# A change to a kernel

A Trainium2 kernel in raw Bass. Each change is traced through the code before it is run; then its result is given, and at the end why.

## The inputs

From the reference program:

~~~python
D_MODEL = 1024
BATCH = 1
SEQ = 128
DEPTH = 2
DEC_BATCH = 1
DEC_SEQ = 512
PAST_LEN = 128
GRID_W = 64
H_A = 4
D_A = 64
H_B = 4
D_B = 128
CONV_K = 5
CHUNK = 64
H_C = 4
D_C = 128
WIN_R = 8
WIN_C = 16
N_EXPERTS = 16
D_EXPERT = 1024
EC_FACTOR = 2
Q_BLOCK = 128
ROPE_BASE = 10000.0
EPS = 1e-6
NEG = -1e30
W_A = H_A * 2 * D_A
W_B = H_B * D_B
W_C = H_C * D_C
SPLIT_SIZES = (W_A, W_A, W_A,
               W_B, W_B, W_B, W_B,
               2 * H_B, 2 * H_B,
               W_C, W_C, W_C,
               D_MODEL, D_MODEL, D_MODEL)
D_IN = 3 * W_A + 4 * W_B + 4 * H_B + 3 * W_C + 3 * D_MODEL
kernel_name = 'hybrid_diffusion_prefix_trunk_step'
_drawn_inputs = setup_inputs
def setup_inputs(seed: int = 0) -> dict:
    key = jax.random.key(seed)
    keys = iter(jax.random.split(key, 40))
    def nrm(shape, scale):
        return jax.random.normal(next(keys), shape, jnp.float32) * scale
    D = D_MODEL
    dt = jnp.exp(jax.random.uniform(next(keys), (DEPTH, 2, H_B), jnp.float32, math.log(1e-3), math.log(1e-1)))
    return {
        'x_prompt': nrm((BATCH, SEQ, D), 1.0),
        'x_sample': nrm((DEC_BATCH, DEC_SEQ, D), 1.0),
        'c': nrm((DEC_BATCH, D), 1.0),
        'cache_diff_k': nrm((DEC_BATCH, DEPTH, PAST_LEN, H_A, 2 * D_A), 1.0),
        'cache_diff_v': nrm((DEC_BATCH, DEPTH, PAST_LEN, H_A, 2 * D_A), 1.0),
        'cache_na_k': nrm((DEC_BATCH, DEPTH, PAST_LEN, H_C, D_C), 1.0),
        'cache_na_v': nrm((DEC_BATCH, DEPTH, PAST_LEN, H_C, D_C), 1.0),
        'state_delta': nrm((DEC_BATCH, DEPTH, 2, H_B, D_B, D_B), 0.1),
        'c_ctx': nrm((D,), 1.0),
        'w_ada': nrm((DEPTH, D, 6 * D), 0.5 * D ** -0.5),
        'b_ada': nrm((DEPTH, 6 * D), 0.02),
        'g_norm1': 1.0 + nrm((DEPTH, D), 0.02),
        'g_norm2': 1.0 + nrm((DEPTH, D), 0.02),
        'w_in': nrm((DEPTH, D, D_IN), D ** -0.5),
        'conv_w': nrm((DEPTH, CONV_K, 3 * W_B), CONV_K ** -0.5),
        'a_log': jnp.log(jax.random.uniform(next(keys), (DEPTH, 2, H_B), jnp.float32, 1.0, 16.0)),
        'dt_bias': jnp.log(jnp.expm1(dt)),
        'g_onorm': 1.0 + nrm((DEPTH, D_B), 0.02),
        'lam_qk': nrm((DEPTH, 4, D_A), 0.1),
        'g_subln': 1.0 + nrm((DEPTH, 2 * D_A), 0.02),
        'rpb': nrm((DEPTH, H_C, 2 * WIN_R - 1, 2 * WIN_C - 1), 0.1),
        'w_br_a': nrm((DEPTH, W_A, D), W_A ** -0.5),
        'w_br_b': nrm((DEPTH, W_B, D), W_B ** -0.5),
        'w_br_c': nrm((DEPTH, W_C, D), W_C ** -0.5),
        'w_out': nrm((DEPTH, D, D), D ** -0.5),
        'w_router': nrm((DEPTH, D, N_EXPERTS), D ** -0.5),
        'w_e_gate': nrm((DEPTH, N_EXPERTS, D, D_EXPERT), D ** -0.5),
        'w_e_up': nrm((DEPTH, N_EXPERTS, D, D_EXPERT), D ** -0.5),
        'w_e_down': nrm((DEPTH, N_EXPERTS, D_EXPERT, D), D_EXPERT ** -0.5),
        'g_final': 1.0 + nrm((D,), 0.02),
    }
def setup_inputs(seed=0):
    import zlib
    import numpy as np
    out = dict(_drawn_inputs(seed))
    spreads = {}
    factors = {'cache_na_k': 3.719,
     'cache_na_v': 3.182,
     'state_delta': 3.342,
     'g_norm2': 6.615,
     'g_onorm': 8.0,
     'g_subln': 8.0,
     'rpb': 64.0,
     'g_final': 8.555}
    for name, (base, spread) in spreads.items():
        noise = np.random.default_rng([zlib.crc32(name.encode()), seed]).standard_normal(out[name].shape)
        drawn = base * np.exp(spread * noise) if base else spread * noise
        out[name] = __import__('jax').numpy.asarray(drawn.astype(out[name].dtype))
    for name, factor in factors.items():
        out[name] = (out[name] * factor).astype(out[name].dtype)
    return out
~~~

## The kernel

This version passes the check below. Parts that the changes do not touch are left out, as marked.

~~~python
import math
from contextlib import ExitStack
import numpy as np
import concourse.bass as bass
from concourse import mybir
F32 = mybir.dt.float32
ALU = mybir.AluOpType
ACT = mybir.ActivationFunctionType
AX = mybir.AxisListType.X
P = 128
D = 1024
KD = D // P
DEPTH = 2
TS, TP = 512, 128
T = TS + TP
NT = T // P
NTS = TS // P
H = 4
BR = H * P
# ... lines 20 to 36 left out
V_BADA, V_G1, V_G2, V_CONV, V_GO, V_GS = 0, 48, 56, 64, 124, 125
V_ROWS = 126
# ... lines 39 to 91 left out
def constants():
# ... lines 93 to 119 left out
    put("pm64", (np.arange(P) % SLS)[:, None])
    put("pm32", (np.arange(P) % SLOTP)[:, None])
    put("eps", np.full((P, 1), EPS))
    return c
# ... lines 124 to 131 stand in the diff
        self.nc, self.ctx = nc, ctx
    def __missing__(self, name):
        self[name] = self.ctx.enter_context(self.nc.semaphore(name))
        return self[name]
class Chain:
    def __init__(self, eng, sem):
        self.eng, self.sem, self.n = eng, sem, 0
    def mark(self, ins):
        ins.then_inc(self.sem, 1)
        self.n += 1
    def wait(self):
        self.eng.wait_ge(self.sem, self.n)
    def link(self, ins):
        self.mark(ins)
        self.wait()
def build(nc, A, O):
    with ExitStack() as ctx:
        sig = Signals(nc, ctx)
        def sb(name, words):
            return ctx.enter_context(nc.sbuf_tensor(name, [P, words], F32))
# ... lines 152 to 154 left out
        cst = sb("cst", CSTW)
        ones = sb("ones", P)
        vcol = sb("vcol", V_ROWS)
        vrow = sb("vrow", P)
        ccol = sb("ccol", 24)
        mod = sb("mod", 96)[:, :].rearrange("p (m g) -> p m g", g=2)
        amod = sb("amod", 32)[:, :].rearrange("p (n k g) -> p n k g", n=2, k=KD)
        small = sb("small", 528)
        al, dtb = small[:, 0:8], small[:, 8:16]
        lq = small[:, 16:272]
# ... lines 165 to 170 stand in the diff
            return cst[:, o:o + w]
        ident = C("ident")
        def at(off, shape):
            n = int(np.prod(shape))
            v = arena[:, off:off + n]
            if len(shape) == 2:
                v = v.rearrange("p (a b) -> p a b", a=shape[0])
            if len(shape) == 3:
                v = v.rearrange("p (a b c) -> p a b c", a=shape[0], b=shape[1])
            return v
        obT, oaT, ocT = at(0, (H, T)), at(2560, (H, T)), at(5120, (H, T))
        cT = [at(2560 + 2560 * i, (H, T)) for i in range(3)]
        ktok, vtok = at(10240, (NT, BR)), at(12800, (NT, BR))
        otok = at(7680, (NT, BR))
# ... lines 185 to 188 left out
        sqb, rt = at(NS, (2, T)), at(NS + 2 * T, (2, T))
        (gE, gL, gA, gLT, gAT, gD, gDT, gD2, gD2T, gD4, gD4T, gX, c32, c64, c128, gVB, gKB, gKD) = [
            at(17408 + 512 * i, (H, P)) for i in range(18)]
        aQ, aK, aV = at(7680, (H, T)), at(10240, (H, T)), at(12800, (NT, BR))
# ... lines 193 to 205 stand in the diff
        xtmp, xtmpp = at(0, (2, TS)), at(2 * TS, (H, TP))
        XE = at(0, (NE, KD, SL))
        h2tok = at(15872, (NT, D))
        oneh = at(20992, (NTS, NE * SLS))
# ... lines 210 to 229 left out
        ps = [ctx.enter_context(nc.psum_tensor(f"unit{i}", [P, 512], F32)) for i in range(2)]
        W = [ctx.enter_context(nc.psum_tensor(f"work{i}", [P, 512], F32)) for i in range(6)]
# ... lines 232 to 234 left out
        def h4(ap):
            return ap[:, :].rearrange("p (h c) -> p h c", h=H)
        def tile_t(t):
            return slice(t * P, (t + 1) * P)
        GRP = ((0, slice(0, TS)), (1, slice(TS, T)))
        nega = sc[:, 0:8]
        gg = sc[:, 8:48].rearrange("p (t c) -> p t c", t=NT)
        beta = sc[:, 48:88].rearrange("p (t c) -> p t c", t=NT)
        gt1_, gt2_ = sc[:, 88:128].rearrange("p (t c) -> p t c", t=NT), sc[:, 128:168].rearrange("p (t c) -> p t c", t=NT)
# ... lines 244 to 251 stand in the diff
        block = ctx.enter_context(nc.Block())
        @block.sync
        def _(sp):
# ... lines 255 to 280 left out
        def _(pool):
# ... lines 282 to 286 left out
            for l in range(DEPTH):
                if l:
                    pool.wait_ge(sig["x_added"], l * 20)
                rows = [(V_BADA, 48, A["b_ada"][l].rearrange("(m p) -> m p", p=P)),
# ... lines 291 to 326 left out
                for h in range(H):
                    for qt in range(NTS):
                        m = l * H * NTS + n
                        b = bmt[:, n % 2, :]
                        if n >= 2:
                            pool.wait_ge(sig["bias_used"], m - 1)
                        for rr in range(P // GRID_W):
# ... lines 334 to 336 left out
                            pool.dma_start(b[rr * GRID_W:(rr + 1) * GRID_W, :]
                                           .rearrange("p (i w) -> p i w", i=GROWS), src)\
                                .then_inc(sig[f"bias{n % 2}_loaded"], 16)
# ... lines 340 to 347 left out
        def _(pe):
            mm = nc.tensor.matmul
            tr = nc.tensor.transpose
# ... lines 351 to 416 left out
            for l in range(DEPTH):
# ... lines 418 to 454 left out
                for i, (d, t) in enumerate(GROUPS):
# ... lines 456 to 508 left out
                    for s, cm in enumerate((c32, c64, c128)):
                        m = 3 * n + s
                        pe.wait_ge(sig["s_ready"], m + 1)
# ... lines 512 to 544 left out
                for h in range(H):
# ... lines 546 to 549 left out
                    tr(W[1][:, 0:TP], otok[:, NTS, tile_t(h)], ident).then_inc(sig["o_turned"], 1)
                for br in range(2):
# ... lines 552 to 564 left out
                    nb = 2 * l + br
                    pe.wait_ge(sig["cache_loaded"], 64 * (l + 1))
                    for h in range(H):
                        tr(W[3][:, tile_t(h)], ctok[br][:, h, :], ident)
                    pe.wait_ge(sig["unit_emptied"], unit_no(l, names[1], 0, 5))
                    for h in range(H):
                        last = tr(W[4][:, tile_t(h)], aK[:, h, TS:T], ident)
                    last.then_inc(sig["keys_turned"], 1)
                    pe.wait_ge(sig["keys_ready"], nb + 1)
                    pe.wait_ge(sig["new_k_copied"], nb + 1)
# ... lines 575 to 630 stand in the diff
                    project(l, "wo", half, merged,
                            wait=(lambda k: (sig["merged_ready"], 30 * (l + 1))) if half == 0 else None)
                norm_sums(2 * l + 1)
                pe.wait_ge(sig["h_ready"], (2 * l + 2) * KD)
# ... lines 635 to 650 left out
                tr(W[4][0:NE, 0:TP], aff[:, NTS, :], ident).then_inc(sig["aff_turned"], 1)
# ... lines 652 to 757 left out
        def _(act):
            a_ = nc.scalar.activation
            ch = Chain(act, sig["act_chain"])
            eps = C("eps")
# ... lines 762 to 802 left out
            for l in range(DEPTH):
# ... lines 804 to 828 left out
                a_(nega, al, ACT.Exp).then_inc(sig["decay_rate"], 1)
                act.wait_ge(sig["dt_abs"], l + 1)
                ch.link(a_(gt2_, gt2_, ACT.Exp, scale=-1.0))
                a_(gt2_, gt2_, ACT.Ln, bias=1.0).then_inc(sig["dt_log"], 1)
                a_(beta, beta, ACT.Sigmoid)\
                    .then_inc(sig["beta_ready"], 1)
                for j in range(2 * H):
# ... lines 836 to 840 left out
                    a_(sqb[:, j % 2, :], cT[j // H][:, j % H, :], ACT.Square).then_inc(sig["qk_squared"], 1)
# ... lines 842 to 853 left out
                a_(rt[:, 1, TS:T], W[3][:, 0:TP], ACT.Sqrt, bias=eps).then_inc(sig["qk_rooted"], 1)
                for t in range(NT):
                    act.wait_ge(sig["kv_turned"], NT * l + t + 1)
                    a_(ktok[:, t, :], W[0][:, :], ACT.Copy).then_inc(sig["ktok_ready"], 1)
                for i, (d, t) in enumerate(GROUPS):
                    n = NG * l + i
                    act.wait_ge(sig["gdiff_ready"], n + 1)
                    a_(gE, gE, ACT.Exp, scale=-1.0).then_inc(sig["decay_ready"], 1)
                    a_(eg, gcum, ACT.Exp)
                    a_(egl, glast, ACT.Exp)
                    a_(kds, gdif, ACT.Exp).then_inc(sig["decays_ready"], 1)
                    act.wait_ge(sig["la_turned"], n + 1)
                    a_(gLT, h4(W[0]), ACT.Copy).then_inc(sig["lt_ready"], 1)
                    a_(gAT, h4(W[3]), ACT.Copy).then_inc(sig["at_ready"], 1)
                    act.wait_ge(sig["d2_computed"], n + 1)
                    a_(gD2, h4(W[1]), ACT.Copy).then_inc(sig["d2_ready"], 1)
                    act.wait_ge(sig["d4_computed"], n + 1)
                    a_(gD4, h4(W[1]), ACT.Copy).then_inc(sig["d4_ready"], 1)
                    act.wait_ge(sig["d8_computed"], n + 1)
                    a_(gD2T, h4(W[1]), ACT.Copy).then_inc(sig["d8t_ready"], 1)
                    act.wait_ge(sig["x3_turned"], n + 1)
                    a_(gD, h4(W[1]), ACT.Copy).then_inc(sig["s0_ready"], 1)
                    for s in range(3):
                        act.wait_ge(sig["ct_computed"], 3 * n + s + 1)
                        a_(gD2, h4(W[2]), ACT.Copy).then_inc(sig["y_ready"], 1)
                    act.wait_ge(sig["w_computed"], n + 1)
                    a_(gDT, h4(W[1]), ACT.Copy, scale=-1.0).then_inc(sig["w_ready"], 1)
                    act.wait_ge(sig["vnew_computed"], n + 1)
                    a_(gD4, h4(W[0]), ACT.Copy).then_inc(sig["vnew_ready"], 1)
# ... lines 883 to 887 left out
                a_(orms, orms, ACT.Sqrt, bias=eps, scale=1.0 / P).then_inc(sig["o_rooted"], 1)
                act.wait_ge(sig["delta_turned"], H * (l + 1))
                act.wait_ge(sig["state_stored"], 32 * (l + 1))
                act.wait_ge(sig["lam_dots"], l + 1)
                a_(lam4[:, 2:4], lam4[:, 0:2], ACT.Exp).then_inc(sig["lam_exp"], 1)
                for br in range(2):
# ... lines 894 to 900 stand in the diff
                        copy_unit(unit_no(l, names[0], 0, 1 + h), aQ[:, h, 0:TS])
                    ada(l, 8 if br == 0 else 11)
                    copy_context(unit_no(l, names[1]), aK[:, :, TS:T])
                    for h in range(H):
                        copy_unit(unit_no(l, names[1], 0, 1 + h), aK[:, h, 0:TS])
                    if br == 0:
                        ada(l, 9)
                    for t in range(NT):
                        copy_unit(unit_no(l, names[2], 0, t), aV[:, t, :])
# ... lines 910 to 912 left out
                    act.dma_start(O["new_diff_v" if br == 0 else "new_na_v"][0, l].rearrange("t h d -> t (h d)"),
                                  aV[:, NTS, :]).then_inc(sig["new_v_stored"], 16)
                    act.wait_ge(sig["keys_turned"], nb + 1)
                    a_(ckT, h4(W[3]), ACT.Copy).then_inc(sig["keys_ready"], 1)
                    if nb:
                        act.wait_ge(sig["new_k_stored"], 16 * nb)
                    a_(ktp, W[4][:, :], ACT.Copy).then_inc(sig["new_k_copied"], 1)
# ... lines 920 to 958 stand in the diff
                    for half in range(2):
                        g = 2 * b + half
                        if g:
# ... lines 962 to 965 left out
                        copy_context(unit_no(l, "br" + s, half), brsp)
# ... lines 967 to 971 left out
                def gate_units(name, i, j, half, v, gbase):
# ... lines 973 to 976 left out
                    for k in range(4):
                        last = a_(xtmpp[:, k, :], bank[:, tile_t(k)], ACT.Copy,
                                  scale=mod[:, gbase + 4 * half + k, 1:2])
                    emptied(last)
                    for k in range(4):
                        if k >= 2:
                            act.wait_ge(sig["x_added"], v + k)
                        emptied(a_(xtmp[:, k % 2, :], unit(n + 1 + k)[:, :], ACT.Copy,
                                   scale=mod[:, gbase + 4 * half + k, 0:1]))
# ... lines 986 to 989 left out
                for half in range(2 * NT):
# ... lines 991 to 994 left out
                    if half == 1:
                        act.wait_ge(sig["logits_shifted"], l + 1)
                        a_(aff, affs, ACT.Exp).then_inc(sig["logits_exp"], 1)
# ... lines 998 to 1008 left out
                def gate_hidden(e, half):
# ... lines 1010 to 1013 left out
                    a_(hgate[0:SL, half, :], ps[q % 2][0:SL, :], ACT.Silu).then_inc(sig["even_emptied"], 1)
                def copy_turned(e, half):
# ... lines 1016 to 1018 left out
                    a_(hidT[:, e % 2, 4 * half:4 * half + 4, :],
                       W[half][:, 0:4 * SL].rearrange("p (m s) -> p m s", m=4), ACT.Copy).then_inc(sig["hidT_ready"], 1)
                def copy_down(e):
# ... lines 1022 to 1026 left out
                    a_(YP[r:r + SLP, e // 4, 0:512], ps[q % 2][SLS:SL, :], ACT.Copy).then_inc(sig["even_emptied"], 1)
# ... lines 1028 to 1057 left out
        def _(dve):
            v_ = nc.vector
            ch = Chain(dve, sig["vec_chain"])
            TT, TSC, STT = v_.tensor_tensor, v_.tensor_scalar, v_.scalar_tensor_tensor
            def cols4(x, w=P):
                return x.unsqueeze(2).to_broadcast([P, H, w])
# ... lines 1064 to 1076 left out
            for l in range(DEPTH):
                lam0 = 0.8 - 0.6 * math.exp(-0.3 * l)
# ... lines 1079 to 1092 left out
                ch.wait()
# ... lines 1094 to 1112 left out
                STT(gt2_, gt1_, -1.0, gt1_, ALU.mult, ALU.max).then_inc(sig["dt_abs"], 1)
# ... lines 1114 to 1131 left out
                for i, (d, t) in enumerate(GROUPS):
# ... lines 1133 to 1152 left out
                    TT(gA, gA, h4(W[2]), ALU.mult).then_inc(sig["la_ready"], 1)
                    dve.wait_ge(sig["decays_ready"], n + 1)
                    ch.wait()
# ... lines 1156 to 1162 left out
                    v_.tensor_copy(gD2T, h4(W[2])).then_inc(sig["d2t_ready"], 1)
# ... lines 1164 to 1166 left out
                    TT(gX, gX, h4(W[4]), ALU.add).then_inc(sig["x1_ready"], 1)
                    ch.mark(TT(c32, gLT, heads(C("m32")), ALU.mult))
                    dve.wait_ge(sig["x1_ready"], n + 1)
                    dve.wait_ge(sig["d8_computed"], n + 1)
                    TT(gX, gX, h4(W[2]), ALU.add).then_inc(sig["x2_ready"], 1)
                    ch.mark(TT(c64, gLT, heads(C("m64")), ALU.mult))
                    dve.wait_ge(sig["x2_ready"], n + 1)
                    dve.wait_ge(sig["x3_computed"], n + 1)
                    TT(gX, gX, h4(W[4]), ALU.add).then_inc(sig["x3_ready"], 1)
# ... lines 1176 to 1182 stand in the diff
                            ch.mark(TT(gX, gX, h4(W[1]), ALU.subtract))
                            TT(gD, gD, h4(W[4]), ALU.subtract).then_inc(sig["s_ready"], 1)
                            ch.wait()
                            dve.wait_ge(sig["s_ready"], 3 * n + s + 2)
                        else:
                            TT(gD, gD, h4(W[4]), ALU.subtract).then_inc(sig["inverse_ready"], 1)
                    dve.wait_ge(sig["qs_computed"], n + 1)
                    ch.link(TT(gL, h4(W[2]), cols4(eg), ALU.mult))
# ... lines 1191 to 1200 left out
                    ch.wait()
# ... lines 1202 to 1225 left out
                for br in range(2):
                    nb = 2 * l + br
                    if br == 0:
                        for j in range(2 * H):
# ... lines 1230 to 1232 left out
                            ch.wait()
                            ch.mark(TT(rot, rot, C("sin"), ALU.mult))
                            ch.link(TT(x, x, C("cos"), ALU.mult))
                            TT(x, x, rot, ALU.add).then_inc(sig["rotated"], 1)
                            dve.wait_ge(sig["rotated"], 2 * H * l + j + 1)
                    else:
                        dve.wait_ge(sig["unit_emptied"], unit_no(l, "ada", 11, 1))
                        ch.link(TT(mod[:, 16:48, :], mod[:, 16:48, :],
                                   vcol[:, 16:48].unsqueeze(2).to_broadcast([P, 32, 2]), ALU.add))
                        STT(amod[:, 1], mod[:, 32:40, :], 1.0, vcol[:, V_G2:V_G2 + 8].unsqueeze(2).to_broadcast([P, KD, 2]),
                            ALU.add, ALU.mult).then_inc(sig["mod2_ready"], 1)
                    if br == 0:
# ... lines 1245 to 1302 stand in the diff
                            if b == 0:
                                TT(dst, gate, prod, ALU.mult).then_inc(sig["merged_ready"], 1)
                            else:
                                ch.link(TT(prod, gate, prod, ALU.mult))
                                TT(dst, dst, prod, ALU.add).then_inc(sig["merged_ready"], 1)
                        n = unit_no(l, "br" + "abc"[b], half)
# ... lines 1309 to 1313 left out
                def add_x(n, half):
                    dve.wait_ge(sig["unit_emptied"], n + 1)
                    x = xT[:, 4 * half:4 * half + 4, :]
                    TT(x[:, :, TS:T], x[:, :, TS:T], xtmpp, ALU.add).then_inc(sig["x_added"], 1)
                    for k in range(4):
                        dve.wait_ge(sig["unit_emptied"], n + 2 + k)
                        TT(x[:, k, 0:TS], x[:, k, 0:TS], xtmp[:, k % 2, :], ALU.add).then_inc(sig["x_added"], 1)
# ... lines 1321 to 1349 left out
                TSC(posm[0:NE, :], posm[0:NE, :], -1.0, None, ALU.add).then_inc(sig["slots_ready"], 1)
# ... lines 1351 to 1366 left out
                v_.tensor_reduce(gslp, tmpp, AX, ALU.add).then_inc(sig["slotgate_ready"], 1)
                dve.wait_ge(sig["slotgate_ready"], l + 1)
                ch.wait()
# ... lines 1370 to 1378 left out
                def gate_up(e, half):
# ... lines 1380 to 1382 left out
                    TT(hid[0:SL, half, :], ps[q % 2][0:SL, :], hgate[0:SL, half, :], ALU.mult)                        .then_inc(sig["odd_emptied"], 1)
# ... lines 1384 to 1404 left out
def kernel(**inputs):
# ... lines 1406 to 1409 left out
    for name, a in list(inputs.items()) + [("consts", constants())]:
        a = np.ascontiguousarray(a)
        arrays[f"in_{name}"] = a
        A[name] = nc.dram_tensor(f"in_{name}", a.shape, F32, kind="ExternalInput").ap()
# ... lines 1414 to 1418 left out
~~~

## The check

Each version is built for the chip and then run in the instruction-level simulator with its race detector on. The run must end, and the outputs must be finite and agree with the reference within bounds. A version can fail by a data race, a semaphore race, a deadlock, NaN or inf, wrong values, a read of memory that it has not written, or a refusal by the build. The simulator fills memory that was never written with NaN and refuses most reads of bytes that still belong to an earlier tile.

## Change 1, to the kernel above

~~~diff
--- before.py
+++ after.py
@@ -124,8 +124,9 @@
 GROUPS = [(0, 0), (1, 3), (0, 1), (1, 2), (0, 2), (1, 1), (0, 3), (1, 0), (0, 4), (1, 4)]
 NG = len(GROUPS)
 ADDS = [g in ((0, 2), (1, 1), (0, 3), (1, 0), (1, 4)) for g in GROUPS]
-AUNITS = [(h, qt) for h in range(H) for qt in range(NT)]
+AUNITS = [(-1, NTS)] + [(h, qt) for h in range(H) for qt in range(NTS)]
 NA = len(AUNITS)
+NPV = 1 + H
 class Signals(dict):
     def __init__(self, nc, ctx):
         super().__init__()
@@ -165,6 +166,7 @@
         wab = small[:, 272:400].rearrange("p (k c) -> p k c", k=KD)
         wrt = small[:, 400:528].rearrange("p (k c) -> p k c", k=KD)
         sc = sb("sc", 256)
+        stat = sb("stat", 96)
         arena = sb("arena", 26880)
         def C(name):
             o, w = CST[name]
@@ -193,13 +195,14 @@
         ctok = [at(15360 + 1024 * i, (H, P)) for i in range(2)]
         cval = [at(15872 + 1024 * i, (H, P)) for i in range(2)]
         ckT = at(17408, (H, P))
-        prob = at(17920, (2, T))
-        comb = at(19200, (T,))
-        aT = at(19840, (NT, TS))
-        bmt = at(22400, (2, TS))
-        rot = at(23424, (TS,))
-        ktp = at(25216, (BR,))
-        sq1, rt1 = at(23936, (T,)), at(24576, (T,))
+        prob = [at(17920 + 1280 * i, (2, T)) for i in range(2)]
+        comb = [at(20480 + 512 * i, (TS,)) for i in range(2)]
+        combx = [at(21504 + 512 * i, (NTS, P)) for i in range(2)]
+        aT = at(22528, (NT, TS))
+        bmt = at(25088, (2, TS))
+        ktp = at(26112, (BR,))
+        rot = at(17920, (TS,))
+        sq1, rt1 = at(17920, (2, T)), at(19200, (2, T))
         merged = at(7680, (KD, T))
         gsig = at(12800, (4, T))
         brs, brsp = at(15360, (2, TS)), at(16384, (H, TP))
@@ -244,8 +247,8 @@
         gcum, glast, eg, egl, kds, bexp, gdif = [sc[:, 168 + 4 * i:172 + 4 * i] for i in range(7)]
         lamc = sc[:, 196:197]
         lam4 = sc[:, 197:201]
-        mx, rs, cf = sc[:, 204:208], sc[:, 208:212], sc[:, 212:216]
-        nm = sc[:, 216:218]
+        mx, nm, rs, cf = [[stat[:, 16 * i + a:16 * i + b] for i in range(2)] for a, b in ((0, 4), (4, 6), (6, 10), (10, 12))]
+        mxp, nmp, rsp, cfp = [stat[:, 32 + 8 * i:40 + 8 * i] for i in range(4)]
         orms = sc[:, 220:240]
         sof = sc[:, 240:245]
         top8 = sc[:, 248:256]
@@ -575,56 +578,80 @@
                     if br == 0:
                         pe.wait_ge(sig["rotated"], 2 * H * (l + 1))
                     pe.wait_ge(sig["unit_emptied"], unit_no(l, names[2], 0, NT))
-                    for i, (h, qt) in enumerate(AUNITS):
+                    comps = 2 if br == 0 else 1
+                    kd = P // comps
+                    def scores(i):
+                        h, qt = AUNITS[i]
+                        s = W[3 * (i % 2):3 * (i % 2) + 3]
+                        if i >= 2:
+                            pe.wait_ge(sig["exps_ready"], NA * nb + i - 1)
+                        if h < 0:
+                            for g in range(H):
+                                for c in range(comps):
+                                    rows = slice(c * kd, (c + 1) * kd)
+                                    last = mm(s[c][:, tile_t(g)], aQ[rows, g, TS:T], aK[rows, g, TS:T],
+                                              start=True, stop=True)
+                        else:
+                            for c in range(comps):
+                                rows = slice(c * kd, (c + 1) * kd)
+                                q = aQ[rows, h, tile_t(qt)]
+                                if c == 0:
+                                    mm(s[2][:, 0:P], q, ckT[rows, h, :], start=True, stop=True)
+                                    last = mm(s[0][:, :], q, aK[rows, h, 0:TS], start=True, stop=True)
+                                else:
+                                    mm(s[1][:, :], q, aK[rows, h, 0:TS], start=True, stop=True)
+                                    last = mm(s[2][:, P:2 * P], q, ckT[rows, h, :], start=True, stop=True)
+                        last.then_inc(sig["scores_computed"], 1)
+                    def turn(i):
+                        h, qt = AUNITS[i]
                         n = NA * nb + i
-                        comps = 2 if br == 0 else 1
-                        kd = P // comps
-                        if n:
-                            pe.wait_ge(sig["probs_ready"], n)
-                        for c in range(comps):
-                            rows = slice(c * kd, (c + 1) * kd)
-                            q = aQ[rows, h, tile_t(qt)]
-                            if qt < NTS:
-                                mm(W[c][:, :], q, aK[rows, h, 0:TS], start=True, stop=True)
-                                last = mm(W[2 + 3 * c][:, 0:P], q, ckT[rows, h, :], start=True, stop=True)
-                            else:
-                                last = mm(W[2 + 3 * c][:, 0:P], q, aK[rows, h, TS:T], start=True, stop=True)
-                        last.then_inc(sig["scores_computed"], 1)
                         pe.wait_ge(sig["probs_ready"], n + 1)
                         if i:
                             pe.wait_ge(sig["probs_copied"], n)
-                        if qt < NTS:
-                            for kt in range(NTS):
-                                tr(W[3][:, tile_t(kt)], comb[:, tile_t(kt)], ident)
-                            tr(W[4][:, 0:P], comb[:, TS:T], ident).then_inc(sig["probs_turned"], 1)
+                        for kt in range(NTS):
+                            last = tr(ps[0][:, tile_t(kt)], comb[i % 2][:, tile_t(kt)], ident)
+                        last.then_inc(sig["probs_turned"], 1)
+                        if qt == NTS - 1:
+                            pe.wait_ge(sig["attn_out"], NPV * nb + 1 + h)
+                            for t in range(NTS):
+                                last = tr(ps[1][:, tile_t(t)], combx[h % 2][:, t, :], ident)
+                            last.then_inc(sig["ctx_turned"], 1)
+                    def weigh(h):
+                        if h < 0:
+                            pe.wait_ge(sig["probs_copied"], NA * nb + 1)
+                            for g in range(H):
+                                last = mm(ps[1][:, tile_t(g)], aV[:, NTS, tile_t(g)], aT[:, NTS, tile_t(g)],
+                                          start=True, stop=True)
                         else:
-                            tr(W[4][:, 0:P], comb[:, TS:T], ident).then_inc(sig["probs_turned"], 1)
-                        if qt == NTS - 1:
-                            m = 2 * (H * nb + h)
-                            pe.wait_ge(sig["probs_copied"], n + 1)
-                            if m:
-                                pe.wait_ge(sig["attn_out"], m)
+                            pe.wait_ge(sig["probs_copied"], NA * nb + 1 + NTS * (h + 1))
+                            pe.wait_ge(sig["ctx_copied"], H * nb + h + 1)
                             for kt in range(NT):
                                 v = aV[:, kt, tile_t(h)] if kt < NTS else cval[br][:, h, :]
-                                last = mm(W[0][:, :], v, aT[:, kt, :], start=kt == 0, stop=kt == NT - 1)
-                            last.then_inc(sig["pv_computed"], 1)
-                            if br == 0:
-                                pe.wait_ge(sig["sub_squared"], 2 * (H * l + h) + 1)
-                                mm(W[1][:, :], ones[:, :], sq1[:, 0:TS], start=True, stop=True)\
-                                    .then_inc(sig["sub_summed"], 1)
-                            pe.wait_ge(sig["attn_out"], m + 1)
-                        if qt == NTS:
-                            m = 2 * (H * nb + h) + 1
-                            pe.wait_ge(sig["probs_copied"], n + 1)
-                            mm(W[0][:, 0:P], aV[:, NTS, tile_t(h)], aT[:, NTS, 0:P], start=True, stop=True)\
-                                .then_inc(sig["pv_computed"], 1)
-                            if br == 0:
-                                pe.wait_ge(sig["sub_squared"], 2 * (H * l + h) + 2)
-                                mm(W[1][:, 0:P], ones[:, :], sq1[:, TS:T], start=True, stop=True)\
-                                    .then_inc(sig["sub_summed"], 1)
-                            pe.wait_ge(sig["attn_out"], m + 1)
+                                last = mm(ps[1][:, :], v, aT[:, kt, :], start=kt == 0, stop=kt == NT - 1)
+                        last.then_inc(sig["pv_computed"], 1)
+                    scores(0)
+                    scores(1)
+                    for i in range(NA):
+                        if i + 2 < NA:
+                            scores(i + 2)
+                        if i and AUNITS[i - 1][1] >= NTS - 1:
+                            weigh(AUNITS[i - 1][0])
+                        turn(i)
+                    weigh(H - 1)
+                    pe.wait_ge(sig["attn_out"], NPV * (nb + 1))
+                    if br == 0:
+                        for h in range(H):
+                            n = H * l + h
+                            pe.wait_ge(sig["sub_squared"], n + 1)
+                            if h >= 2:
+                                pe.wait_ge(sig["sub_rooted"], n - 1)
+                            mm(W[2 * (h % 2)][:, :], ones[:, :], sq1[:, h % 2, 0:TS], start=True, stop=True)
+                            mm(W[2 * (h % 2) + 1][:, 0:TP], ones[:, :], sq1[:, h % 2, TS:T], start=True, stop=True)\
+                                .then_inc(sig["sub_summed"], 1)
                 for b, (s, src) in enumerate((("a", oaT), ("b", obT), ("c", ocT))):
                     for half in range(2):
+                        if s == "a" and half == 0:
+                            pe.wait_ge(sig["sub_scaled"], H * (l + 1))
                         project(l, "g" + s, half, hT)
                         project(l, "br" + s, half, src, kk=H)
                 for half in range(2):
@@ -894,7 +921,6 @@
                     nb = 2 * l + br
                     names = ("qa", "ka", "va") if br == 0 else ("qc", "kc", "vc")
                     if br == 1:
-                        act.wait_ge(sig["attn_out"], 2 * H * nb)
                         act.wait_ge(sig["new_v_stored"], 16 * nb)
                     copy_context(unit_no(l, names[0]), aQ[:, :, TS:T])
                     for h in range(H):
@@ -920,39 +946,74 @@
                     act.wait_ge(sig["new_k_copied"], nb + 1)
                     act.dma_start(O["new_diff_k" if br == 0 else "new_na_k"][0, l].rearrange("t h d -> t (h d)"),
                                   ktp).then_inc(sig["new_k_stored"], 16)
-                    for i, (h, qt) in enumerate(AUNITS):
-                        n = NA * nb + i
-                        scale = 0.125 if br == 0 else 1.0
+                    def exps(i):
+                        h, qt = AUNITS[i]
+                        n, p = NA * nb + i, i % 2
+                        s = W[3 * p:3 * p + 3]
                         act.wait_ge(sig["maxima_ready"], n + 1)
-                        if br == 0:
+                        if i >= 2:
+                            act.wait_ge(sig["probs_ready"], n - 1)
+                        if h < 0:
+                            for g in range(H):
+                                for c in range(2 - br):
+                                    j = 2 * g + c
+                                    last = a_(prob[p][:, c, tile_t(g)], s[c][:, tile_t(g)], ACT.Exp,
+                                              bias=nmp[:, j:j + 1], scale=0.125 if br == 0 else P ** -0.5,
+                                              accum_out=rsp[:, j:j + 1])
+                        elif br == 0:
                             for c in range(2):
-                                if qt < NTS:
-                                    a_(prob[:, c, 0:TS], W[c][:, :], ACT.Exp, bias=nm[:, c:c + 1], scale=scale,
-                                       accum_out=rs[:, c:c + 1])
-                                last = a_(prob[:, c, TS:T], W[2 + 3 * c][:, 0:P], ACT.Exp, bias=nm[:, c:c + 1],
-                                          scale=scale, accum_out=rs[:, 2 + c:3 + c])
-                            last.then_inc(sig["exps_ready"], 1)
+                                a_(prob[p][:, c, 0:TS], s[c][:, :], ACT.Exp, bias=nm[p][:, c:c + 1], scale=0.125,
+                                   accum_out=rs[p][:, c:c + 1])
+                                last = a_(prob[p][:, c, TS:T], s[2][:, tile_t(c)], ACT.Exp, bias=nm[p][:, c:c + 1],
+                                          scale=0.125, accum_out=rs[p][:, 2 + c:3 + c])
                         else:
-                            s0 = 0 if qt < NTS else TS
-                            a_(prob[:, 0, s0:T], prob[:, 0, s0:T], ACT.Exp, bias=nm[:, 0:1],
-                               accum_out=rs[:, 0:1]).then_inc(sig["exps_ready"], 1)
-                        act.wait_ge(sig["probs_turned"], n + 1)
-                        if qt < NTS:
-                            a_(aT[:, 0:NTS, tile_t(qt)], h4(W[3]), ACT.Copy)
-                            a_(aT[:, NTS, tile_t(qt)], W[4][:, 0:P], ACT.Copy).then_inc(sig["probs_copied"], 1)
+                            last = a_(prob[p][:, 0, :], prob[p][:, 0, :], ACT.Exp, bias=nm[p][:, 0:1],
+                                      accum_out=rs[p][:, 0:1])
+                        last.then_inc(sig["exps_ready"], 1)
+                    def copy_probs(i):
+                        h, qt = AUNITS[i]
+                        act.wait_ge(sig["probs_turned"], NA * nb + i + 1)
+                        if h < 0:
+                            a_(aT[:, NTS, :], ps[0][:, :], ACT.Copy).then_inc(sig["probs_copied"], 1)
+                            return
+                        if qt == 0:
+                            act.wait_ge(sig["pv_computed"], NPV * nb + 1 + h)
+                        a_(aT[:, 0:NTS, tile_t(qt)], h4(ps[0]), ACT.Copy).then_inc(sig["probs_copied"], 1)
+                        if qt == NTS - 1:
+                            act.wait_ge(sig["ctx_turned"], H * nb + h + 1)
+                            a_(aT[:, NTS, :], ps[1][:, :], ACT.Copy).then_inc(sig["ctx_copied"], 1)
+                    def copy_out(h):
+                        act.wait_ge(sig["pv_computed"], NPV * nb + h + 2)
+                        out = oaT if br == 0 else ocT
+                        if h < 0:
+                            a_(out[:, :, TS:T], h4(ps[1]), ACT.Copy).then_inc(sig["attn_out"], 1)
                         else:
-                            a_(aT[:, NTS, 0:P], W[4][:, 0:P], ACT.Copy).then_inc(sig["probs_copied"], 1)
-                        if qt >= NTS - 1:
-                            m = 2 * (H * nb + h) + (qt - NTS + 1)
-                            cols = slice(0, TS) if qt < NTS else slice(TS, T)
-                            wid = cols.stop - cols.start
-                            act.wait_ge(sig["pv_computed"], m + 1)
-                            if br == 0:
-                                a_(sq1[:, cols], W[0][:, 0:wid], ACT.Square).then_inc(sig["sub_squared"], 1)
-                                act.wait_ge(sig["sub_summed"], 2 * (H * l + h) + (qt - NTS + 1) + 1)
-                                a_(rt1[:, cols], W[1][:, 0:wid], ACT.Sqrt, bias=eps, scale=1.0 / P)\
-                                    .then_inc(sig["sub_rooted"], 1)
-                act.wait_ge(sig["attn_out"], 2 * H * (2 * l + 2))
+                            a_(out[:, h, 0:TS], ps[1][:, :], ACT.Copy).then_inc(sig["attn_out"], 1)
+                    exps(0)
+                    exps(1)
+                    for i in range(NA):
+                        if i and AUNITS[i - 1][1] >= NTS - 1:
+                            copy_out(AUNITS[i - 1][0])
+                        copy_probs(i)
+                        if i + 2 < NA:
+                            exps(i + 2)
+                    copy_out(H - 1)
+                    if br == 0:
+                        act.wait_ge(sig["attn_out"], NPV * (nb + 1))
+                        act.wait_ge(sig["probs_ready"], NA * (nb + 1))
+                        for h in range(2):
+                            a_(sq1[:, h % 2, :], oaT[:, h, :], ACT.Square).then_inc(sig["sub_squared"], 1)
+                        for h in range(H):
+                            n = H * l + h
+                            act.wait_ge(sig["sub_summed"], n + 1)
+                            if h < 2:
+                                a_(sq1[:, h % 2, :], oaT[:, h + 2, :], ACT.Square).then_inc(sig["sub_squared"], 1)
+                            if h >= 2:
+                                act.wait_ge(sig["sub_scaled"], n - 1)
+                            a_(rt1[:, h % 2, 0:TS], W[2 * (h % 2)][:, :], ACT.Sqrt, bias=eps, scale=1.0 / P)
+                            a_(rt1[:, h % 2, TS:T], W[2 * (h % 2) + 1][:, 0:TP], ACT.Sqrt, bias=eps, scale=1.0 / P)\
+                                .then_inc(sig["sub_rooted"], 1)
+                act.wait_ge(sig["attn_out"], 2 * NPV * (l + 1))
                 act.wait_ge(sig["new_v_stored"], 32 * (l + 1))
                 act.wait_ge(sig["new_k_stored"], 32 * (l + 1))
                 for b, s in enumerate("abc"):
@@ -1176,7 +1237,7 @@
                     ch.link(TT(c128, gLT, heads(C("m128")), ALU.mult))
                     dve.wait_ge(sig["x3_ready"], n + 1)
                     dve.wait_ge(sig["s0_ready"], n + 1)
-                    v_.tensor_copy(mx[:, 0:1], ident[:, 0:1]).then_inc(sig["s_ready"], 1)
+                    v_.tensor_copy(mx[0][:, 0:1], ident[:, 0:1]).then_inc(sig["s_ready"], 1)
                     for s in range(3):
                         dve.wait_ge(sig["tct_computed"], 3 * n + s + 1)
                         if s < 2:
@@ -1245,58 +1306,87 @@
                         dve.wait_ge(sig["lam_exp"], l + 1)
                         ch.link(TT(lamc, lam4[:, 3:4], lam4[:, 2:3], ALU.subtract))
                         ch.link(TSC(lamc, lamc, -lam0, None, ALU.add))
-                    for i, (h, qt) in enumerate(AUNITS):
-                        n = NA * nb + i
-                        s0 = 0 if qt < NTS else TS
+                    def maxima(i):
+                        h, qt = AUNITS[i]
+                        n, p = NA * nb + i, i % 2
+                        s = W[3 * p:3 * p + 3]
                         dve.wait_ge(sig["scores_computed"], n + 1)
+                        if h < 0:
+                            m = mxp.rearrange("p (g c) -> p g c", c=2)
+                            if br == 0:
+                                ch.mark(v_.tensor_reduce(m[:, :, 1], h4(s[1]), AX, ALU.max))
+                            ch.link(v_.tensor_reduce(m[:, :, 0], h4(s[0]), AX, ALU.max))
+                            scale = -0.125 if br == 0 else -P ** -0.5
+                            mn = nmp.rearrange("p (g c) -> p g c", c=2)[:, :, 0:2 - br]
+                            TSC(mn, m[:, :, 0:2 - br], scale, None, ALU.mult).then_inc(sig["maxima_ready"], 1)
+                        elif br == 0:
+                            ch.mark(v_.tensor_reduce(mx[p][:, 2:4], s[2][:, 0:2 * P].rearrange("p (c k) -> p c k", c=2),
+                                                     AX, ALU.max))
+                            ch.mark(v_.tensor_reduce(mx[p][:, 0:1], s[0][:, :], AX, ALU.max))
+                            ch.link(v_.tensor_reduce(mx[p][:, 1:2], s[1][:, :], AX, ALU.max))
+                            ch.link(TT(mx[p][:, 2:4], mx[p][:, 0:2], mx[p][:, 2:4], ALU.max))
+                            TSC(nm[p], mx[p][:, 2:4], -0.125, None, ALU.mult).then_inc(sig["maxima_ready"], 1)
+                        else:
+                            k = l * H * NTS + h * NTS + qt
+                            dve.wait_ge(sig["bias_ready"], k + 1)
+                            ch.mark(STT(prob[p][:, 0, 0:TS], s[0][:, :], P ** -0.5, bmt[:, k % 2, :],
+                                        ALU.mult, ALU.add))
+                            ch.link(TSC(prob[p][:, 0, TS:T], s[2][:, 0:P], P ** -0.5, None, ALU.mult))
+                            v_.tensor_reduce(mx[p][:, 0:1], prob[p][:, 0, :], AX, ALU.max)\
+                                .then_inc(sig["bias_used"], 1)
+                            dve.wait_ge(sig["bias_used"], k + 1)
+                            TSC(nm[p][:, 0:1], mx[p][:, 0:1], -1.0, None, ALU.mult).then_inc(sig["maxima_ready"], 1)
+                    def combine(i):
+                        h, qt = AUNITS[i]
+                        n, p = NA * nb + i, i % 2
+                        dve.wait_ge(sig["exps_ready"], n + 1)
+                        if i >= 2:
+                            dve.wait_ge(sig["probs_turned"], n - 1)
+                        if h >= 2 and qt == 0:
+                            dve.wait_ge(sig["ctx_turned"], H * nb + h - 1)
+                        if h < 0:
+                            cm = comb[p].rearrange("p (g k) -> p g k", g=H)
+                            pc = [prob[p][:, c, 0:TS].rearrange("p (g k) -> p g k", g=H) for c in range(2)]
+                            cfg = cfp.rearrange("p (g c) -> p g c", c=2)
+                            rsg = rsp.rearrange("p (g c) -> p g c", c=2)
+                            ch.link(v_.reciprocal(cfg[:, :, 0:2 - br], rsg[:, :, 0:2 - br]))
+                            if br == 0:
+                                ch.link(TSC(cfg[:, :, 1], cfg[:, :, 1], lamc, None, ALU.mult))
+                                ch.mark(TT(cm, pc[1], cols4(cfg[:, :, 1]), ALU.mult))
+                                ch.link(TT(pc[0], pc[0], cols4(cfg[:, :, 0]), ALU.mult))
+                                TT(cm, pc[0], cm, ALU.add).then_inc(sig["probs_ready"], 1)
+                            else:
+                                TT(cm, pc[0], cols4(cfg[:, :, 0]), ALU.mult).then_inc(sig["probs_ready"], 1)
+                            return
+                        x = combx[h % 2][:, qt, :]
                         if br == 0:
-                            for c in range(2):
-                                ch.mark(v_.tensor_reduce(mx[:, 2 + c:3 + c], W[2 + 3 * c][:, 0:P], AX, ALU.max))
-                            if qt < NTS:
-                                ch.mark(v_.tensor_reduce(mx[:, 0:1], W[0][:, :], AX, ALU.max))
-                                ch.link(v_.tensor_reduce(mx[:, 1:2], W[1][:, :], AX, ALU.max))
-                                ch.link(TT(mx[:, 2:4], mx[:, 0:2], mx[:, 2:4], ALU.max))
-                            ch.wait()
-                            TSC(nm, mx[:, 2:4], -0.125, None, ALU.mult).then_inc(sig["maxima_ready"], 1)
-                            dve.wait_ge(sig["exps_ready"], n + 1)
-                            if qt < NTS:
-                                ch.link(TT(rs[:, 2:4], rs[:, 0:2], rs[:, 2:4], ALU.add))
-                            ch.link(v_.reciprocal(cf[:, 0:2], rs[:, 2:4]))
-                            ch.link(TT(cf[:, 1:2], cf[:, 1:2], lamc, ALU.mult))
-                            ch.link(TSC(comb[:, s0:T], prob[:, 1, s0:T], cf[:, 1:2], None, ALU.mult))
-                            STT(comb[:, s0:T], prob[:, 0, s0:T], cf[:, 0:1], comb[:, s0:T], ALU.mult, ALU.add)\
+                            ch.link(TT(rs[p][:, 2:4], rs[p][:, 0:2], rs[p][:, 2:4], ALU.add))
+                            ch.link(v_.reciprocal(cf[p], rs[p][:, 2:4]))
+                            ch.link(TT(cf[p][:, 1:2], cf[p][:, 1:2], lamc, ALU.mult))
+                            ch.link(TSC(prob[p][:, 1, :], prob[p][:, 1, :], cf[p][:, 1:2], None, ALU.mult))
+                            ch.mark(STT(x, prob[p][:, 0, TS:T], cf[p][:, 0:1], prob[p][:, 1, TS:T], ALU.mult, ALU.add))
+                            STT(comb[p], prob[p][:, 0, 0:TS], cf[p][:, 0:1], prob[p][:, 1, 0:TS], ALU.mult, ALU.add)\
                                 .then_inc(sig["probs_ready"], 1)
                         else:
-                            if qt < NTS:
-                                k = l * H * NTS + h * NTS + qt
-                                dve.wait_ge(sig["bias_ready"], k + 1)
-                                ch.mark(STT(prob[:, 0, 0:TS], W[0][:, :], P ** -0.5, bmt[:, k % 2, :],
-                                            ALU.mult, ALU.add))
-                            ch.link(TSC(prob[:, 0, TS:T], W[2][:, 0:P], P ** -0.5, None, ALU.mult))
-                            if qt < NTS:
-                                v_.tensor_reduce(mx[:, 0:1], prob[:, 0, s0:T], AX, ALU.max).then_inc(sig["bias_used"], 1)
-                                dve.wait_ge(sig["bias_used"], k + 1)
-                            else:
-                                ch.link(v_.tensor_reduce(mx[:, 0:1], prob[:, 0, s0:T], AX, ALU.max))
-                            TSC(nm[:, 0:1], mx[:, 0:1], -1.0, None, ALU.mult).then_inc(sig["maxima_ready"], 1)
-                            dve.wait_ge(sig["exps_ready"], n + 1)
-                            ch.link(v_.reciprocal(cf[:, 0:1], rs[:, 0:1]))
-                            TSC(comb[:, s0:T], prob[:, 0, s0:T], cf[:, 0:1], None, ALU.mult)\
+                            ch.link(v_.reciprocal(cf[p][:, 0:1], rs[p][:, 0:1]))
+                            ch.mark(TSC(x, prob[p][:, 0, TS:T], cf[p][:, 0:1], None, ALU.mult))
+                            TSC(comb[p], prob[p][:, 0, 0:TS], cf[p][:, 0:1], None, ALU.mult)\
                                 .then_inc(sig["probs_ready"], 1)
-                        if qt >= NTS - 1:
-                            m = 2 * (H * nb + h) + (qt - NTS + 1)
-                            cols = slice(0, TS) if qt < NTS else slice(TS, T)
-                            wid = cols.stop - cols.start
-                            dve.wait_ge(sig["pv_computed"], m + 1)
-                            if br == 0:
-                                dve.wait_ge(sig["sub_rooted"], 2 * (H * l + h) + (qt - NTS + 1) + 1)
-                                ch.link(v_.reciprocal(rt1[:, cols], rt1[:, cols]))
-                                ch.link(TSC(rt1[:, cols], rt1[:, cols], vcol[:, V_GS:V_GS + 1], 1.0 - lam0,
-                                            ALU.mult, ALU.mult))
-                                TT(oaT[:, h, cols], W[0][:, 0:wid], rt1[:, cols], ALU.mult)\
-                                    .then_inc(sig["attn_out"], 1)
-                            else:
-                                v_.tensor_copy(ocT[:, h, cols], W[0][:, 0:wid]).then_inc(sig["attn_out"], 1)
+                    maxima(0)
+                    maxima(1)
+                    for i in range(NA):
+                        combine(i)
+                        if i + 2 < NA:
+                            maxima(i + 2)
+                    ch.wait()
+                    if br == 0:
+                        for h in range(H):
+                            n = H * l + h
+                            r = rt1[:, h % 2, :]
+                            dve.wait_ge(sig["sub_rooted"], n + 1)
+                            ch.link(v_.reciprocal(r, r))
+                            ch.link(TSC(r, r, vcol[:, V_GS:V_GS + 1], 1.0 - lam0, ALU.mult, ALU.mult))
+                            TT(oaT[:, h, :], oaT[:, h, :], r, ALU.mult).then_inc(sig["sub_scaled"], 1)
                 for b in range(3):
                     for half in range(2):
                         def merge(dst, gate, prod):
~~~

### Trace

1. The diff, in order.
- AUNITS becomes (-1,4) plus 16 (h,qt) pairs, so NA=17. NPV=5.
- `stat` is added, 96 words.
- The arena is re-laid: prob, comb and combx are doubled, aT, bmt, ktp and rot move, and sq1/rt1 become (2,T).
- mx, nm, rs and cf move into `stat`, with packed mxp, nmp, rspand cfp for the context unit.
- PE: scores, turn and weigh are pipelined over W[0:3]/W[3:6], ps[0] and ps[1], followed by a sub-norm loop and a `sub_scaled` wait.
- ACT: one `attn_out` wait is removed; exps, copy_probs, copy_out and a sub-norm loop are added.
- DVE: the s_ready copy uses mx[0]; maxima, combine and scaling are new.

2. Arena words.
- ckT 17408–17920, prob 17920–20480, comb to 21504, combx to 22528, aT (2560) to 25088, bmt to 26112, ktp to 26624. The arena has 26880.
- rot (17920–18432), sq1 (to 19200) and rt1 (to 20480) lie over prob only.
- `stat` slices for i=0,1 are 0:12 and 16:28; the context ones are 32:64. They are disjoint, and the growth is 384 bytes.

3. Does rot over prob race? DVE finishes every rotation and waits on `rotated` before maxima(0). ACT writes prob only after `maxima_ready`. The order holds.

4. bmt now lies on gVB and gKB instead of gD4 to c32. The wait guarding the first two bias loads is in omitted lines. The old place also lay on gate buffers, but the exact wait cannot be read here. ktp lands on gKD; ACT writes it after `delta_turned` and `state_stored`, behind the delta work.

5. Score banks. scores(i+2) waits `exps_ready` NA*nb+i+1, so unit i's exp is complete, and that exp itself followed DVE's maxima. scores(2) waits 1; scores(16) waits 15 (nb=0). At the start of a branch, `keys_ready` and `new_k_copied` free W[3] and W[4].

6. Could the two row groups meet in s[2]? The order is s[2] rows 0:64, s[0], s[1] rows 64:128, s[2] rows 64:128. The Trainium skill says different row tiles must not access one bank at once, and that matmuls start and end in program order. The last write to s[2] follows the 512-column s[1] on its own rows, and s[0] follows the first s[2] write, so the two s[2] writes are separated. Both write complete `start=True` results to disjoint columns, so cleared bits harm nothing.

7. First trips, nb=0.
- DVE maxima(0),(1) need scores 1,2. ACT runs exps(0),(1). DVE combine(0) gives probs_ready=1 and maxima(2) needs scores(2), which needs exps_ready 1.
- PE turn(0) gives probs_turned=1. ACT copy_probs(0) gives probs_copied=1, then exps(2) needs maxima_ready 3 and probs_ready 1.
- PE i=1: scores(3), weigh(-1) on probs_copied 1, turn(1). ACT i=1: copy_out(-1) on pv_computed 1 gives attn_out 1.
- DVE combine(2) needs probs_turned 1. Nothing circular appears.

8. Middle trip, i=4 (h=0, qt=3). turn(4) waits attn_out 1, then turns combx[0] into ps[1] and gives ctx_turned 1. ACT copies ps[0] and then ps[1], giving probs_copied 5 and ctx_copied 1. At i=5 weigh(0) waits exactly 5 and 1. ACT copy_out(0) waits pv_computed 2, and copy_probs(5) with h=1, qt=0 waits the same 2, so aT is not overwritten early. For combx, combine(9) with h=2 waits ctx_turned 1.

9. Last trip, i=16. turn(16) waits attn_out 4 (after copy_out(2)). weigh(3) waits probs_copied 17 and ctx_copied 4. copy_out(3) waits pv_computed 5, giving attn_out 5=NPV. The later waits, NPV*(nb+1) and 2*NPV*(l+1), match.

10. Are ps[0] and ps[1] free of projection units? PE waits for the V units. Any unit ACT copies after them precedes exps(0) in its stream, and turn(0) waits on `probs_ready`, which depends on it. Leaving attention, weigh(3) needed all of probs_copied and PE then waits attn_out, so both are evacuated before the next projections.

11. Values. The context unit uses index 2g+c in nmp and rsp, and cfg reads the same grouping. Scales are 0.125 and P**-0.5 with matching negative maxima. Branch 1 touches only c=0, so no unwritten column is read. Transposed context probabilities fill aT[:, NTS, tile g], matching weigh(-1). rs[2:4] gets rs[0:2] added, as before. No operand is on GpSimd, and each two-input DVE instruction takes at most one PSUM tensor.

12. Small-buffer reuse. nm[p] is rewritten by maxima(i+2), after combine(i) waited on exp i. rs[p] and prob[p] are rewritten by ACT only after `probs_ready` of unit i-2. In branch 1 maxima(i+2) writes prob[p] on DVE straight after combine(i)'s reads, and `scores_computed` does not prove those reads complete. This is a write after a read on one engine. The skill describes VectorE as strict FIFO, and its measured same-engine hazard is a read after a write. The later STT streams behind the earlier input reads, so this has no shown failure but is the closest ordering point.

13. Sub-norm. ACT waits probs_ready 17 before writing sq1 over prob. Squares 0,1 give sub_squared 2; after sub_summed 1 and 2, squares 2,3 reuse the slots. PE h=2 waits sub_squared 3 and sub_rooted 1; ACT h=2 waits sub_summed 3 and sub_scaled 1. DVE gives sub_scaled 1 after sub_rooted 1. No cycle. Each oaT head is squared before its root, so scaling cannot spoil the square. PE waits sub_scaled 4(l+1) before the first branch-a project.

14. The removed ACT wait guarded aQ against PE. In branch 0 ACT now passes sub_summed 4, which PE issues after all attention matmuls, so overwriting aQ, aK and aV is ordered. W[3] in branch 1 is reused after projection units whose emptying follows ACT's last root; the exact project calls are omitted.

15. Weighing. No fault is met in the printed lines. The riskiest new accesses are ps[1] shared by three uses, closed by `pe.wait_ge(sig["attn_out"], NPV * nb + 1 + h)` and the `ctx_copied` wait, and the DVE rewrite of prob in step 12. Omitted bias guards leave some doubt. The forecast is a pass.

Verdict before the run: it passes the check (chance of passing: 77 in 100).

### Result

The version failed with a data race.

~~~text
PsumBankConflict: PSUM bank conflict (core 0): PE WRITE(work5) and the earlier PE WRITE(work5) both use PSUM bank 7, partitions 0-31, and nothing orders them: the earlier instruction is PE instruction #2097 and engine PE is only synchronized with PE instructions through #2088. PSUM collision: two Tensor Engine matmuls from different row tiles (stationary operands at SBUF partitions 0 and 64, tiling mode 64x128) write the same PSUM bank quadrant (partitions 0-127 and 0-127) without ordering. The PE array runs different row tiles of one tiling mode concurrently; on trn2 this is NRT error 1004 (PSUM_COLLISION) at 4 or more fp32 columns per matmul and silently wrong sums at 1-2 columns.
Prior Instruction I-3226 :  PE Matmult out=[dt.float32@work5_set:[[512, 128], [1, 128]]] in=[dt.float32@arena_set+17408:[[26880, 64], [1, 128]], dt.float32@arena_set+7680:[[26880, 64], [1, 128]]] start_tensor_calc=True stop_tensor_calc=True tile_size=(64, 128) tile_position=(0, 0) 
Current Instruction I-3229 :  PE Matmult out=[dt.float32@work5_set+128:[[512, 128], [1, 128]]] in=[dt.float32@arena_set+1737728:[[26880, 64], [1, 128]], dt.float32@arena_set+1728000:[[26880, 64], [1, 128]]] start_tensor_calc=True stop_tensor_calc=True tile_size=(64, 128) tile_position=(64, 0)  update:S[scores_computed]++1
~~~

## Trying a fix

Step 6 of the trace found the pair of writes but took the matmuls between them for ordering. In `scores(1)`, I-3226 is the row-0 write of `s[2]` (`work5`), I-3229 the row-64 write; PE #2097 is the former, and PE is synchronized only through #2088. A completion wait between them is needed.

~~~diff
--- before.py
+++ after.py
@@ -597,8 +597,10 @@
                                 q = aQ[rows, h, tile_t(qt)]
                                 if c == 0:
-                                    mm(s[2][:, 0:P], q, ckT[rows, h, :], start=True, stop=True)
+                                    mm(s[2][:, 0:P], q, ckT[rows, h, :], start=True, stop=True)\
+                                        .then_inc(sig["cache_scored"], 1)
                                     last = mm(s[0][:, :], q, aK[rows, h, 0:TS], start=True, stop=True)
                                 else:
                                     mm(s[1][:, :], q, aK[rows, h, 0:TS], start=True, stop=True)
+                                    pe.wait_ge(sig["cache_scored"], (NA - 1) * nb + i)
                                     last = mm(s[2][:, P:2 * P], q, ckT[rows, h, :], start=True, stop=True)
                         last.then_inc(sig["scores_computed"], 1)
~~~

The wait sits before the row-64 write. Placeholder count must match the increments of every branch: each of the two branches raises `cache_scored` once for each of its NA - 1 = 16 units with `h >= 0`, so unit i of branch nb has the count 16 * nb + i, and no deadlock follows. The context unit keeps its row tiles in separate banks. One more semaphore is taken. The DVE rewrite of `prob` in step 12 and the left-out bias guard remain the larger risks. Chance of passing: 76 in 100.

The patched version failed with a data race.

~~~text
RaceCondition: Single-core race (core 0)
WRITE(arena) without proper synchronization with prior op READ(arena) which is DVE instruction #780, but this WRITE is only synchronized with DVE instructions through #779.
Prior Instruction I-16092 : DVE TensorTensor wait:S[vec_chain]>=487 out=[dt.float32@arena_set+20480:[[26880, 128], [1, 512]]] in=[dt.float32@arena_set+17920:[[26880, 128], [1, 512]], dt.float32@stat_set+56:[[96, 128], [2, 4], [0, 128]]] op=AluOpType.mult  update:S[probs_ready]++1
[cut]
~~~

### A second try, on top of the first

The run shows the PSUM fault no longer reported; another that it hid now shows. The prior reader, DVE #780 (I-16092), reads arena 17920, `prob[0]`, with `stat` 56, `cfp`: the context `TT` of `combine(0)` in branch 1. The writer's line is cut; it is synchronized only through #779. It is likely the first `STT` of `maxima(2)`, the next code on DVE, which writes `prob[0][:, 0, 0:TS]`. Its `scores_computed` wait rests on `exps_ready`, not on `probs_ready`; step 12 met this order and let it pass. The change dropped the old `probs_ready` wait of the scores. `maxima(i)` must wait for `combine(i - 2)`, whose increment brings `probs_ready` to NA * nb + i - 1 = n - 1. One wait in branch 1 covers the `STT`, the following `TSC` and every later unit.

~~~diff
--- before.py
+++ after.py
@@ -1331,4 +1331,5 @@
                         else:
                             k = l * H * NTS + h * NTS + qt
+                            dve.wait_ge(sig["probs_ready"], n - 1)
                             dve.wait_ge(sig["bias_ready"], k + 1)
                             ch.mark(STT(prob[p][:, 0, 0:TS], s[0][:, :], P ** -0.5, bmt[:, k % 2, :],
~~~

DVE runs `combine(i - 2)`, then `maxima(i)`, then `combine(i - 1)`, so count n - 1 has always been issued before the wait and the next increment comes after it: no deadlock. At i = 1 the count is 17 * nb, all of the earlier branches. Branch 0 writes no `prob` in `maxima`. Checked reuses of `mx`, `nm`, `cf` and `comb` pass through other engines' waits. Left-out guards of `bmt` and later arena users are the remaining doubt. Chance of passing: 80 in 100.

The patched version passed the check.

The run confirms both waits together: the first try had already cleared the PSUM conflict alone, and the second wait removed the race on `prob`; nothing was run on a chip. The patch cures both faults that the check reported. It gives up the overlap of a unit's last cache matmul with its first, and in branch 1 the overlap of `maxima(i)` with the end of `combine(i - 2)`. The score pipeline stays.

## Why change 1 failed

The deciding rule is in the first message, and the PSUM page of the Trainium skill agrees: different row tiles may not access one bank at the same time, and software must synchronize them. The old lines wrote `W[2 + 3 * c]`, so each component had its own bank. Whether a chip collides here is unclear. Two 512-column matmuls stand between the writes and matmuls start in program order, so the spacing may keep them apart, but no run measures this pattern.

For the second fault, the checker wants a read's completion to be known before the same engine overwrites its bytes. The old PE loop waited for `probs_ready` at `n` before the next unit's scores, which DVE awaited. Harm on a chip from that write after read is not shown.

The trace in hindsight. Step 6 went wrong. It found the exact pair and quoted the row-tile rule, then closed it with "so the two s[2] writes are separated". That took in-order start and end plus two intervening matmuls as ordering, although the rule asks for synchronization by software. The printed code showed it: no `pe.wait_ge` lies between the two `s[2]` writes.

Step 12 found that `maxima(i + 2)` rewrites `prob[p]` after `combine(i)` with nothing that proves the reads complete, and dismissed it on FIFO order. The run after the first try reported the race on `prob`, and the patched version, with a wait there, passed.

Step 4 misnamed the old `bmt`: 22400–23424 covers part of `gD4`, all of `gD4T` and part of `gX`, and ends before `c32` at 23552.

To carry over. When a change moves matmuls from different row tiles of one tiling mode into one PSUM bank and the same 32-partition quadrant, look for a semaphore wait, direct or through another engine, or an explicit drain, that orders the later write after the earlier one has completed, and do not count intervening matmuls or disjoint columns as order. When it removes a wait, look also for same-engine rewrites that the wait had ordered after earlier reads.
